# A change to a kernel

A Trainium2 kernel in raw Bass. Each change is traced through the code before it is run; then its result is given, and at the end why.

## The inputs

From the reference program:

~~~python
D_MODEL = 1024
BATCH = 1
SEQ = 2048
DEPTH = 1
EXPAND = 2
D_MIX = EXPAND * D_MODEL
D_CONV = D_MIX // 2
D_GMLP = D_MIX - D_CONV
CONV_GROUPS = 8
CONV_GROUP_DIM = D_CONV // CONV_GROUPS
GMLP_HEADS = 8
GMLP_HEAD_DIM = D_GMLP // GMLP_HEADS
CONV_WIDTH = 31
CONV_HALF = CONV_WIDTH // 2
CHUNK = 128
EPS = 1e-6
D_IN = 3 * D_CONV + 3 * D_GMLP
SPLITS = (D_CONV, 2 * D_CONV, 3 * D_CONV, 3 * D_CONV + D_GMLP, 3 * D_CONV + 2 * D_GMLP)
_first_inputs = first_inputs
_narrow_inputs = first_inputs
D_MIX_2 = D_MODEL
HYENA_WIDTH = D_MIX_2 // 2
POOL_WIDTH = D_MIX_2 - HYENA_WIDTH
HYENA_ORDER = 2
N_DIRECTIONS = 2
SHORT_CONV = 3
FILTER_EMB = 33
FILTER_BANDS = (FILTER_EMB - 1) // 2
FILTER_HIDDEN = 64
FAST_DECAY_PCT = 0.3
SLOW_DECAY_PCT = 1.5
DECAY_TARGET = 1e-2
POOL_WINDOWS = (2, 4, 8, 16)
POOL_GROUP = POOL_WIDTH // len(POOL_WINDOWS)
HYENA_IN = (HYENA_ORDER + 1) * HYENA_WIDTH
PROJ_WIDTH = HYENA_IN + HYENA_WIDTH + 2 * POOL_WIDTH
GRID_W = 64
ATT_HEADS = 8
def setup_inputs(seed=0):
    out = dict(first_inputs(seed))
    for name, value in second_inputs(seed + 1).items():
        if name != "x":
            out[name + "_2"] = value
    for name, value in third_inputs(seed + 2).items():
        if name != "x":
            out[name + "_3"] = value
    return out
def setup_inputs(seed=0):
    import zlib
    import numpy as np
    out = dict(_drawn_inputs(seed))
    spreads = {}
    factors = {'b_out_3': 8.0}
    for name, (base, spread) in spreads.items():
        noise = np.random.default_rng([zlib.crc32(name.encode()), seed]).standard_normal(out[name].shape)
        drawn = base * np.exp(spread * noise) if base else spread * noise
        out[name] = __import__('jax').numpy.asarray(drawn.astype(out[name].dtype))
    for name, factor in factors.items():
        out[name] = (out[name] * factor).astype(out[name].dtype)
    return out
~~~

## The kernel

This version passes the check below. Parts that the changes do not touch are left out, as marked.

~~~python
import math
from contextlib import ExitStack
import numpy as np
import concourse.bass as bass
from concourse import mybir
F32 = mybir.dt.float32
F32R = mybir.dt.float32r
ACT = mybir.ActivationFunctionType
ALU = mybir.AluOpType
AXX = mybir.AxisListType.X
S_LEN = 2048
D = 1024
EPS = 1e-6
TWO_PI = 2 * math.pi
MAGIC = 12582912.0
class K:
    pass
class Sig:
    def __init__(self, c, sem, step, n):
        self.c, self.sem, self.step, self.n, self.at = c, sem, step, n, {}
    def up(self, ev):
        self.n[0] += self.step
        if self.c.counting:
            assert ev not in self.at, ev
            self.at[ev] = self.n[0]
        assert self.at[ev] == self.n[0], ev
        return self.sem, self.step
# ... lines 28 to 31 left out
    def end(self):
        return self.sem, max(self.at.values(), default=0)
class Count:
    def wait_ge(self, sem, value):
        return self
    def then_inc(self, sem, value):
        return self
# ... lines 39 to 43 left out
class Banks:
    def __init__(self, c, banks):
        self.c, self.banks = c, banks
        self.restart()
        self.bank, self.before = {}, {}
    def restart(self):
        self.n, self.held = 0, {}
    def take(self, key):
        b = self.n % len(self.banks)
        self.n += 1
        self.before[key] = self.held.get(b)
        self.held[b] = key
        self.bank[key] = b
        return self.banks[b]
    def __getitem__(self, key):
        return self.banks[self.bank[key]]
def make_context(nc, ctx, A):
    c = K()
    c.nc, c.A, c.counting = nc, A, True
    c.sigs, c.more_banks = [], []
    def sig(name, on=None, step=1):
        if on is None:
            s = Sig(c, ctx.enter_context(nc.semaphore(name)), step, [0])
        else:
            s = Sig(c, on.sem, step, on.n)
        c.sigs.append(s)
        return s
    def dsig(name, on=None):
        return sig(name, on, 16)
    c.sig, c.dsig = sig, dsig
# ... lines 74 to 78 left out
    c.banks = Banks(c, c.P)
    c.top = 0
    def take(n):
        c.top += n
        assert c.top <= 1330
        return c.top - n
    c.take = take
    def view(name, off, *dims, r=False):
        n = 1
        for d in dims:
            n *= d
        assert off + n <= c.NF, (name, off, dims)
        v = nc.alloc_sbuf_tensor_at(name, [128, n], F32R if r else F32, offset=base + 4 * off, align_bytes=4)[:, :]
        if len(dims) == 2:
            return v.rearrange("p (a b) -> p a b", b=dims[1])
        if len(dims) == 3:
            return v.rearrange("p (a b c) -> p a b c", b=dims[1], c=dims[2])
        return v
    c.view = view
# ... lines 98 to 103 left out
    c.R0 = 1330
# ... lines 105 to 111 left out
    c.GD = nc.dram_tensor("g_tiles", (24, 128, S_LEN), F32, kind="Internal").ap()
    c.const_ld, c.const_ms = dsig("const_ld"), sig("const_ms")
    c.by_act, c.by_dve = sig("bank_read_by_act"), sig("bank_read_by_dve")
# ... lines 115 to 119 left out
    c.ost_out = [dsig(f"ost_out{i}") for i in range(4)]
# ... lines 121 to 124 left out
def take_bank(e, c, key, banks=None):
    banks = banks or c.banks
    p = banks.take(key)
    before = banks.before[key]
    if before is not None:
        e.wait_ge(*emptied(c, before))
    return p
# ... lines 132 to 138 left out
        self.H = c.view(f"wsplit_{blk}", off + 2048, ring, 2048, r=True)
# ... lines 140 to 175 left out
        tb, j = i // 4, (i % 4) * 128
# ... lines 177 to 184 left out
def out_half(e, c, p, KT, yh, yl, WO, h, before=None):
# ... lines 186 to 197 left out
def transform_constants():
# ... lines 199 to 224 left out
    wx = np.zeros((128, 32, 3, 2, 32))
    wi = np.zeros((2, 2, 32, 32, 2, 2, 32))
# ... lines 227 to 257 left out
    sg = np.ones((128, 1))
    sg[0:64] = -1.0
    k["k_sg"] = sg
    L = S_LEN
# ... lines 262 to 268 left out
    tb = np.stack([2048 - n - 32 * i for n in range(32)])
# ... lines 270 to 324 left out
def b1_layout(c):
    L = c.b1 = K()
    R0, R2, view, take = c.R0, c.R2, c.view, c.take
    param_cols(c)
    L.ss, L.rstd = view("b1_ss", take(16), 16), view("b1_rstd", take(16), 16)
    L.ms, L.cs = view("b1_ms", take(16), 16), view("b1_cs", take(8), 8)
    L.rows = [view(f"b1_x{i}", R0 + 3 * 8192 + i * 1024, 1024) for i in range(8)] + \
             [view(f"b1_x{8 + i}", R2 + 10240 + i * 1024, 1024) for i in range(8)]
    L.wa = view("w_ada", R0, 6, 8, 512)
# ... lines 334 to 336 left out
    L.W = Stream(c, 1, R2, 4, tiles, lambda n: 2 if n > 40 and n % 2 else 1)
    L.srow = view("ada_row", R2 + 2048, 2048)
    L.grow, L.brow = view("gate_row_sb", R2 + 4096, 1024), view("gate_bias", R2 + 5120, 1024)
    L.tmp = view("ht_tmp", R2 + 6144, 4, 512)
    L.junk = view("b1_junk", R2 + 6144, 1024)
    L.praw = view("par_raw", R2 + 8192, 4, 128)
    o = R2 + 10240
    L.AP = [view("conv_in0", o, 2080), view("conv_in1", o + 2080, 2080)]
    L.CV = view("conv_acc", o + 4160, 2048)
    L.sgt = view("b1_sig", o + 6208, 2, 512)
    L.ost = view("b1_ost", o + 7232, 2, 512)
    L.bst = view("v_stats", take(384), 16, 24)
    L.mv, L.rs = view("v_mv", take(32), 16, 2), view("v_rs", take(16), 16)
    L.s2 = view("x1_ss", take(32), 2, 16)
    L.WO = view("wo1", R0, 16, 2048, r=True)
    L.woraw = view("wo1_raw", R2 + 12288, 4, 1024)
    L.LD = view("o1_ld", R2, 4, 1024)
    L.fg, L.gate = view("final_g", R2 + 4096, 1024), view("gate_b", R2 + 5120, 1024)
    L.BT, L.wsT = view("sg_bias", R2 + 6144, 8, 128), view("w_s_t", R2 + 7168, 8, 128)
    p = [R2 + 8192, R2 + 12288]
    L.yh = [view(f"o1_yh{q}", p[q], 2, 1024, r=True) for q in range(2)]
    L.yl = [view(f"o1_yl{q}", p[q] + 2048, 2, 1024, r=True) for q in range(2)]
    L.sq = [view(f"o1_sq{q}", p[q] + 1024, 1024) for q in range(2)]
    L.red = [view(f"o1_red{q}", p[q] + 3072, 256) for q in range(2)]
    L.mu = [view(f"o1_mu{q}", p[q] + 3328, 128) for q in range(2)]
    L.rsd = [view(f"o1_rsd{q}", p[q] + 3456, 128) for q in range(2)]
    L.X, L.T = view("o1_x", R2 + 16384, 1024), view("o1_t", R2 + 17408, 1024)
    L.GR = c.nc.dram_tensor("gate_row", (1024,), F32, kind="Internal").ap()
    L.VR = c.nc.dram_tensor("v_rows", (S_LEN, D), F32, kind="Internal").ap()
    L.slots, n = [], 0
    for ch in range(8):
        L.slots += [("w", n), ("w", n + 1)]
        for tb in range(4):
# ... lines 370 to 374 left out
        for tb in range(4):
# ... lines 376 to 381 left out
    L.conv, jobs = {}, []
    for at, s in enumerate(L.slots):
        many = {"glu": 4, "a": 4, "gate": 4, "bg": 2, "u": 2, "v": 6, "conv": 62}.get(s[0], 0)
        L.conv[at], jobs = jobs[:many], jobs[many:]
        if s[0] == "conv":
            jobs = [(s[1], h, j) for h in range(2) for j in range(31)]
    L.conv_rest = jobs
    L.ostr, L.sgr, L.sg_user = {}, {}, {}
# ... lines 390 to 397 left out
    L.ost_at = {n: s for s, n in L.ostr.items()}
    sig, dsig = c.sig, c.dsig
    L.par_zero, L.par_ld, L.par_tr = sig("par_zero"), dsig("par_ld"), sig("par_turned")
    L.x_ld = [dsig(f"x_ld{q}") for q in range(4)]
    L.ost_out = [dsig(f"b1_out{q}", L.x_ld[q]) for q in range(2)]
    L.wa_ld = [dsig(f"w_ada_ld{q}") for q in range(2)]
    L.brow_ld = dsig("gate_bias_ld")
    L.stat, L.scaled = sig("b1_row_stats"), sig("b1_rows_scaled")
    L.ada, L.ms_done = sig("ada_done"), sig("ada_shift_scale")
    L.gate_st = dsig("gate_row_st")
    L.pads = sig("conv_pads")
    L.conv_step = sig("conv_step")
    L.cv_out = [dsig(f"conv_out{h}") for h in range(2)]
    L.bn = sig("v_stats_done")
    L.wo_ld = [dsig(f"wo_ld{r}") for r in range(4)]
    L.wo_hi, L.wo_lo_dve, L.wo_lo_pool = sig("wo_hi"), sig("wo_lo_dve"), sig("wo_lo_pool")
    c.wo_ld, c.wo_hi, c.wo_lo_dve, c.wo_lo_pool = L.wo_ld, L.wo_hi, L.wo_lo_dve, L.wo_lo_pool
    L.mv_done, L.o_ld, L.c_ld = sig("v_mean_var"), [dsig(f"o1_ld{q}") for q in range(4)], dsig("o1_const_ld")
    L.o_act, L.o_dve, L.o_pool, L.o_pe = sig("o1_act"), sig("o1_dve"), sig("o1_pool"), sig("o1_pe")
    L.xin, L.x1_st = dsig("o1_x_ld"), dsig("x1_st")
def b1_sp(e, c):
    L, A = c.b1, c.A
# ... lines 420 to 432 left out
        for ch, h, j in steps:
# ... lines 434 to 453 left out
    L = c.b1
# ... lines 455 to 458 left out
    L = c.b1
# ... lines 460 to 481 left out
    L = c.b1
# ... lines 483 to 485 left out
    L, A, col = c.b1, c.A, c.col
# ... lines 487 to 504 left out
        e.activation(L.junk, L.rows[i], ACT.Square, accum_out=L.ss[:, i:i + 1]).then_inc(*L.stat.up(("sq", i)))
# ... lines 506 to 510 left out
    for tb in range(4):
# ... lines 512 to 532 left out
        elif s[0] in ("glu", "bg"):
# ... lines 534 to 541 left out
        elif s[0] in ("gate", "v"):
# ... lines 543 to 569 left out
    L = c.b1
    if r >= 2:
        e.wait_ge(*L.ost_out[r % 2][1, r - 2])
        before = L.ost_at[r - 2]
# ... lines 574 to 576 left out
    L = c.b1
    e.wait_ge(*L.wo_ld[k % 4][1, k])
    e.activation(L.WO[:, k, 0:1024], L.woraw[:, k % 4, :], ACT.Copy).then_inc(*L.wo_hi.up((1, k)))
def b1_out_act(e, c):
    L, A = c.b1, c.A
# ... lines 582 to 629 left out
        e.activation(L.T, L.X, ACT.Square, accum_out=s).then_inc(*L.o_act.up(("xsq", i)))
# ... lines 631 to 634 left out
        e.activation(L.T, L.X, ACT.Square, accum_out=L.s2[:, 1, i:i + 1]).then_inc(*L.o_act.up(("x1sq", i)))
# ... lines 636 to 638 left out
    L, col = c.b1, c.col
# ... lines 640 to 655 left out
    for tb in range(4):
# ... lines 657 to 676 left out
        for ch, h, j in steps:
# ... lines 678 to 718 left out
    L = c.b1
# ... lines 720 to 722 left out
    L = c.b1
# ... lines 724 to 769 left out
            e.scalar_tensor_tensor(vb[:, h * 128:(h + 1) * 128], c.banks["sp", i, g][:, j * 128:(j + 1) * 128], lgc[:, h:h + 1],
                                   L.BT[:, h, :], ALU.mult, ALU.add).then_inc(*done)
# ... lines 772 to 799 left out
    L = c.b1
    for tb in range(4):
# ... lines 802 to 836 left out
    L = c.b1
# ... lines 838 to 856 left out
    for tb in range(4):
# ... lines 858 to 933 left out
    for tb in range(4):
# ... lines 935 to 941 left out
def b2_layout(c):
    L = c.b2 = K()
    R0, R2, view, sig, dsig = c.R0, c.R2, c.view, c.sig, c.dsig
# ... lines 945 to 948 left out
    o = R2 + 8192
    L.rows = view("b2_rows", o, 8, 1024)
# ... lines 951 to 957 stand in the diff
        nonlocal n
        L.slots.append(("w", n))
# ... lines 960 to 968 left out
    for q in range(1, 4):
        tile("zh", q)
# ... lines 971 to 976 stand in the diff
    L.slots.append(("turn", 11))
# ... lines 978 to 981 left out
    B = c.b1
    L.pw_ld, L.ec_ld = dsig("pool_w_ld", B.wa_ld[0]), dsig("edge_ld", B.wa_ld[1])
    L.scaled = sig("b2_rows_scaled", B.scaled)
# ... lines 985 to 990 stand in the diff
    L.WO, L.woraw = [view(f"wo2_{k}", a, 2048, r=True) for k, a in enumerate(at_w)], [view(f"wo2_raw{k}", a, 2048) for k, a in enumerate(at_w)]
    L.ZT, L.YP = [view("y2_z0", R0 + 14336, 2, 2048), view("y2_z1", R0 + 22528, 2, 2048)], [view("y2_p0", R0 + 36864, 2, 2048), view("y2_p1", R0 + 6144, 2, 2048)]
    L.UT = [view("y2_u0", R0 + 18432, 2, 2048), view("y2_u1", R0 + 43008, 2, 2048)]
    L.yh, L.yl = [view(f"o2_yh{q}", R0 + 26624 + 2048 * q, 1024, r=True) for q in range(2)], [view(f"o2_yl{q}", R0 + 27648 + 2048 * q, 1024, r=True) for q in range(2)]
# ... lines 995 to 1001 left out
def o2_signals(c):
    L, B, H = c.b2, c.b1, c.hy
# ... lines 1004 to 1009 left out
def b1_done(c):
    L = c.b1
    return [L.o_pe["out", 15, 1], L.o_act["rstd2", 1], L.o_dve["x1", 15], L.o_pool["x", 15], L.x1_st[15]]
# ... lines 1013 to 1019 stand in the diff
        e.wait_ge(*s)
    L.W.load(e, 0)
    L.W.load(e, 1)
    ht_load(e, c, 2, c.X1, lambda i: c.b1.x1_st[15], L.rows, range(0, 16, 2))
    e.dma_start(L.pw[:, :, :], A["pool_w_2"][0].rearrange("g c d -> c g d")).then_inc(*L.pw_ld.up(0))
    e.wait_ge(*c.rows_tr[2, 31])
    e.dma_start(L.ec[:, :, :], A["k_ec"].partition_broadcast(128)).then_inc(*L.ec_ld.up(0))
    for s in L.slots:
# ... lines 1028 to 1030 left out
        elif s[0] == "zp":
            kind, n, g, tb = s
            r = L.ostr[s]
            e.wait_ge(*c.by_dve["pw", g, tb])
            e.dma_start(c.Y[4 + g][:, tb * 512:(tb + 1) * 512], L.ost[:, r % 4, :]).then_inc(*c.ost_out[r % 4].up((2, r)))
        elif s[0] == "zh":
# ... lines 1037 to 1039 left out
            e.dma_start(c.GD[q][:, tb * 512:(tb + 1) * 512], L.ost[:, r % 4, :]).then_inc(*c.ost_out[r % 4].up((2, r)))
        elif s[0] == "turn":
# ... lines 1042 to 1047 stand in the diff
    L, pre = c.b2, c.col("pre_norm_g_2")
    for s in b1_done(c):
        e.wait_ge(*s)
    ht_load(e, c, 2, c.X1, lambda i: c.b1.x1_st[15], L.rows, range(1, 8, 2))
# ... lines 1052 to 1058 left out
    for s in L.slots:
# ... lines 1060 to 1063 left out
        elif s[0] == "u":
            kind, n, g, tb = s
            e.wait_ge(*c.proj[2, n, tb])
            if tb == 0:
                if g >= 2:
                    e.wait_ge(*L.mixed[g - 2, 3])
# ... lines 1070 to 1072 left out
        elif s[0] in ("zp", "zh"):
# ... lines 1074 to 1076 left out
            if r >= 4:
                e.wait_ge(*c.ost_out[r % 4][2, r - 4])
            e.activation(L.ost[:, r % 4, :], c.banks[s][:, :], ACT.Silu).then_inc(*c.by_act.up(s))
        elif s[0] == "p":
            kind, n, q, tb = s
            e.wait_ge(*c.proj[2, n, tb])
# ... lines 1083 to 1088 stand in the diff
                e.wait_ge(*L.st_out[n - 1])
            for jg in range(4):
                e.wait_ge(*L.turned[n, jg] if jg < 3 else L.turned[n])
                e.activation(L.ST[:, 512 * jg:512 * jg + 512], c.banks["turn", n, jg][:, :], ACT.Copy).then_inc(*c.by_act.up(("turn", n, jg)))
    for s in b2_projected(c):
        e.wait_ge(*s)
def b2_dve(e, c):
# ... lines 1096 to 1098 left out
    for tb in range(4):
# ... lines 1100 to 1103 left out
        for k in range(8):
            n = 8 * tb + k
# ... lines 1106 to 1111 stand in the diff
        if s[0] == "pool":
            g = s[1]
# ... lines 1114 to 1120 left out
            if g:
                e.wait_ge(*L.pool_step[g - 1, "end"])
            e.tensor_tensor(L.B[2][:, 1:2064], u[:, 0:2063], u[:, 1:2064], ALU.add).then_inc(*L.pool_step.up((g, 0)))
            cur, nxt, lo, hi, d = L.B[2], L.B[3], 1, 2063, 1
            for m in range(g):
# ... lines 1126 to 1128 left out
                cur, nxt, lo, hi, d = nxt, cur, lo + d, hi - d, 2 * d
            e.wait_ge(*L.pool_step[g, g])
            e.tensor_tensor(cur[:, 8:16], cur[:, 8:16], L.ec[:, g, 0:8], ALU.mult).then_inc(*L.pool_step.up((g, "lo")))
            e.tensor_tensor(cur[:, 2048:2056], cur[:, 2048:2056], L.ec[:, g, 8:16], ALU.mult).then_inc(*L.pool_step.up((g, "hi")))
            e.wait_ge(*L.pool_step[g, "hi"])
            e.scalar_tensor_tensor(u[:, 8:2056], cur[:, 8:2056], 1.0 / w, u[:, 8:2056], ALU.mult, ALU.subtract) \
                .then_inc(*L.pool_step.up((g, "end")))
        elif s[0] == "zp":
            kind, n, g, tb = s
            r = L.ostr[s]
            e.wait_ge(*L.mixed[g, tb])
# ... lines 1140 to 1145 stand in the diff
            e.wait_ge(*c.by_act["p", 12 + n, n, 3])
            if n:
                e.wait_ge(*L.turned[n - 1])
                e.wait_ge(*L.taps[n - 1, 2])
            else:
                e.wait_ge(*L.pool_step[3, "end"])
# ... lines 1152 to 1160 left out
def b2_pool(e, c):
# ... lines 1162 to 1168 left out
    for s in L.slots:
        if s[0] == "w":
            for n in L.W.todo[s[1]]:
                L.W.low(e, n)
# ... lines 1173 to 1178 stand in the diff
    for s in b2_projected(c):
        e.wait_ge(*s)
def b2_pe(e, c):
# ... lines 1182 to 1186 left out
    for s in L.slots:
        if s[0] in ("u", "zh", "p", "zp"):
# ... lines 1189 to 1194 left out
            if kind == "zp":
                p = take_bank(e, c, ("pw", g, tb))
# ... lines 1197 to 1202 stand in the diff
            for jg in range(4):
                p = take_bank(e, c, ("turn", n, jg))
# ... lines 1205 to 1210 left out
JOBS = [(0, 0), (0, 1), (1, 0), (1, 1), (0, 2), (0, 3), (1, 2), (1, 3)]
def hy_layout(c):
# ... lines 1213 to 1215 left out
    def al(n):
        o[0] += n
        return o[0] - n
    L.G = view("hy_g", al(2048), 32, 64)
    L.KT, L.AK = view("hy_kt", al(4096), 32, 128), view("hy_ak", al(4096), 32, 128)
    L.KR, L.KI = view("hy_kr", al(4096), 32, 128), view("hy_ki", al(4096), 32, 128)
    L.AD, L.DD, L.T2 = view("hy_ad", al(4096), 32, 128), view("hy_dd", al(4096), 32, 128), view("hy_t2", al(4096), 32, 128)
    L.WX, L.WI = view("hy_wx", al(6144), 32, 192), view("hy_wi", al(4096), 32, 128)
# ... lines 1224 to 1236 stand in the diff
    L.a_st, L.a_ld = dsig("a_shuffle_st", B.x_ld[1]), [dsig(f"a_shuffle_ld{g}") for g in range(4)]
    L.b_st, L.b_ld = dsig("b_shuffle_st", B.x_ld[2]), [dsig(f"b_shuffle_ld{g}") for g in range(4)]
    L.dup1, L.dup2, L.kfix = dsig("k_dup_re", B.par_ld), dsig("k_dup_im", B.cv_out[1]), sig("k_fixed")
    L.u_ld, L.g_ld, L.y_st = [dsig(f"hy_u_ld{r}") for r in range(2)], dsig("hy_gate_ld"), [dsig("hy_y_st0", B.x_ld[3]), dsig("hy_y_st1", B.x1_st)]
# ... lines 1241 to 1261 stand in the diff
    f("dshuffle", 0)
    f("kspec", 0)
    for i in range(8):
# ... lines 1265 to 1271 left out
            f("dshuffle", i + 1)
            f("kspec", i + 1)
# ... lines 1274 to 1286 stand in the diff
        if name == "kgen":
            for g in range(8):
                n = 8 * i + g
                if n >= 2:
# ... lines 1291 to 1305 stand in the diff
            e.wait_ge(*L.a_st[i, 3])
            for g in range(4):
# ... lines 1308 to 1321 left out
        elif name == "ainv":
            if i:
                e.wait_ge(*c.by_dve["ai", i - 1, 3])
            e.dma_start(L.GT[:, :], c.GD[8 + 4 * (od + 1) + ch]).then_inc(*L.g_ld.up(i))
# ... lines 1326 to 1344 stand in the diff
                e.wait_ge(*L.b_st[i - 2, 3])
            elif i == 1:
# ... lines 1347 to 1351 left out
    def phase(name, i):
        od, ch = JOBS[i]
        cs = slice(ch * 128, (ch + 1) * 128)
        if name == "kgen":
            if i:
                e.wait_ge(*L.dr_add[i - 1])
            e.dma_start(L.dr[0:1, :], A["hyena_d_2"][0, od:od + 1, cs]).then_inc(*L.dr_ld.up(i))
            ak_free(i, "kgen")
            for g in range(8):
                e.wait_ge(*L.pe["wk", i, g])
                e.activation(flat(L.AK[:, 4 * g:4 * g + 4, :]), c.banks["wk", i, g][:, :], ACT.Copy).then_inc(*c.by_act.up(("wk", i, g)))
# ... lines 1363 to 1369 left out
        elif name == "da":
            if i:
                e.wait_ge(*L.a_st[i - 1, 3])
            for e_ in range(2):
                for jg in (1, 3):
                    n2 = 16 * e_ + 4 * jg
                    e.wait_ge(*L.pe["da", i, e_, jg])
                    e.activation(flat(L.AD[:, n2:n2 + 4, :]), c.banks["da", i, e_, jg][:, :], ACT.Copy).then_inc(*c.by_act.up(("da", i, e_, jg)))
        elif name == "dshuffle":
# ... lines 1379 to 1382 left out
            for g in range(4):
                e_, jg = g // 2, 2 * (g % 2)
                e.wait_ge(*c.by_dve["da", i, e_, jg])
                e.wait_ge(*c.by_act["da", i, e_, jg + 1])
                e.dma_start(rows[:, 8 * g:8 * g + 8, :], L.AD[:, 8 * g:8 * g + 8, :]).then_inc(*L.a_st.up((i, g)))
        elif name == "kspec":
            if i:
                e.wait_ge(*L.prod[i - 1, 7])
            for g in range(8):
                e.wait_ge(*L.pe["ks", i, g])
                p = c.banks["ks", i, g]
                e.activation(flat(L.KR[0:64, 4 * g:4 * g + 4, :]), p[0:64, :], ACT.Copy).then_inc(*L.kr.up((i, g)))
                e.activation(flat(L.KI[64:128, 4 * g:4 * g + 4, :]), p[64:128, :], ACT.Copy).then_inc(*c.by_act.up(("ks", i, g)))
            e.wait_ge(*L.kr[i, 7])
            e.dma_start(L.KR[64:128, :, :], L.KR[0:64, :, :]).then_inc(*L.dup1.up(i))
        elif name == "binv":
            ak_free(i, "binv")
            for g in range(8):
                e.wait_ge(*L.pe["binv", i, g])
                e.activation(flat(L.AK[:, 4 * g:4 * g + 4, :]), c.banks["bi", i, g][:, :], ACT.Copy).then_inc(*c.by_act.up(("bi", i, g)))
# ... lines 1403 to 1408 left out
        elif name == "ainv" and od == 1 and ch < 2:
            e.wait_ge(*c.by_dve["ai", i, 3])
            e.dma_start(c.GD[4 + ch], L.U[:, i % 2, :]).then_inc(*L.y_st[ch % 2].up(i))
# ... lines 1412 to 1441 stand in the diff
            if i:
                e.wait_ge(*L.pe["ks", i - 1, 7])
            for g in range(8):
# ... lines 1445 to 1449 left out
                if g == 0:
                    e.wait_ge(*c.by_dve["kg", i, 0])
                    e.wait_ge(*L.dr_ld[i])
                    e.tensor_tensor(L.KT[0:1, 0, :], L.KT[0:1, 0, :], L.dr[0:1, :], ALU.add).then_inc(*L.dr_add.up(i))
        elif name == "da":
            if i:
                e.wait_ge(*L.a_st[i - 1, 3])
            for e_ in range(2):
                for jg in (0, 2):
                    n2 = 16 * e_ + 4 * jg
                    e.wait_ge(*L.pe["da", i, e_, jg])
                    e.tensor_copy(flat(L.AD[:, n2:n2 + 4, :]), c.banks["da", i, e_, jg][:, :]).then_inc(*c.by_dve.up(("da", i, e_, jg)))
# ... lines 1462 to 1468 left out
        elif name == "db":
            e.wait_ge(*L.kfix[i, 2])
            for g in range(8):
# ... lines 1472 to 1474 left out
                e.scalar_tensor_tensor(ki, c.banks["db2", i, g][:, :], L.sg[:, 0:1], ki, ALU.mult, ALU.mult).then_inc(*c.by_dve.up(("db2", i, g)))
        elif name == "ainv":
# ... lines 1477 to 1479 left out
            if od == 0:
                e.wait_ge(*L.pe["da", i, 1, 3])
            for jg in range(4):
                js = slice(jg * 512, (jg + 1) * 512)
                e.wait_ge(*L.pe["ainv", i, jg])
                e.tensor_tensor(L.U[:, i % 2, js], c.banks["ai", i, jg][:, :], L.GT[:, js], ALU.mult).then_inc(*c.by_dve.up(("ai", i, jg)))
# ... lines 1486 to 1494 stand in the diff
                e.wait_ge(*c.by_dve["db2", i, g])
                e.tensor_tensor(flat(L.DD[:, 4 * g:4 * g + 4, :]), flat(L.KR[:, 4 * g:4 * g + 4, :]), flat(L.KI[:, 4 * g:4 * g + 4, :]),
                                ALU.add).then_inc(*L.prod.up((i, g)))
# ... lines 1498 to 1514 stand in the diff
        if name == "kgen":
            for g in range(8):
                p = take_bank(e, c, ("kg", i, g))
# ... lines 1518 to 1522 left out
            for g in range(8):
                p = take_bank(e, c, ("wk", i, g))
                e.wait_ge(*(c.by_dve["kg", i, g] if g else L.dr_add[i]))
                e.matmul(p[:, :], L.WK, flat(L.KT[:, 4 * g:4 * g + 4, :]), start=True, stop=True).then_inc(*L.pe.up(("wk", i, g)))
        elif name == "kspec":
# ... lines 1528 to 1533 stand in the diff
        elif name == "da":
            if od == 0:
                e.wait_ge(*L.u_ld[i % 2][i])
            else:
                e.wait_ge(*c.by_dve["ai", i - 2, 3])
            for e_ in range(2):
                for jg in range(4):
                    p = take_bank(e, c, ("da", i, e_, jg))
                    e.matmul(p[:, :], L.WA[:, e_, :], L.U[:, i % 2, jg * 512:(jg + 1) * 512], start=True, stop=True) \
                        .then_inc(*L.pe.up(("da", i, e_, jg)))
        elif name == "db":
            for g in range(8):
# ... lines 1546 to 1548 left out
                for j in range(4):
                    bk, ps = 4 * g + j, slice(j * 128, (j + 1) * 128)
                    e.matmul(p1[:, ps], L.WX[:, bk, 0:128], L.DD[:, bk, :], start=True, stop=True)
                    t = e.matmul(p2[:, ps], L.WX[:, bk, 64:192], L.DD[:, bk, :], start=True, stop=True)
                t.then_inc(*L.pe.up(("db", i, g)))
        elif name == "binv":
# ... lines 1555 to 1560 stand in the diff
                t.then_inc(*L.pe.up(("binv", i, g)))
        elif name == "ainv":
# ... lines 1563 to 1571 left out
def o2_early_loads(e, c):
    L, H, A = c.b2, c.hy, c.A
    def weights(k):
        e.dma_start(L.woraw[k][:, 1024:2048], A["w_out_2"][0][k * 128:(k + 1) * 128, :]).then_inc(*L.wo_ld[k].up(k))
    e.wait_ge(*H.pe["ks", 7, 7])
    for k in range(3):
        weights(k)
    e.wait_ge(*H.pe["db", 7, 7])
    for k in range(3, 6):
        weights(k)
    e.wait_ge(*H.a_st[7, 3])
    for q in range(2):
        e.wait_ge(*H.y_st[q].end())
        e.dma_start(L.UT[0][:, q, :], c.GD[4 + q]).then_inc(*L.u_ld.up(q))
    e.wait_ge(*H.prod[7, 7])
    for k in range(6, 8):
        weights(k)
    for q in range(2):
        e.dma_start(L.ZT[0][:, q, :], c.GD[q]).then_inc(*L.z_ld[0].up(q))
    e.wait_ge(*H.pe["binv", 7, 7])
    for q in range(2):
        e.dma_start(L.ZT[1][:, q, :], c.GD[2 + q]).then_inc(*L.z_ld[1].up(q))
# ... lines 1594 to 1605 left out
def o2_sp(e, c):
    L, H, A = c.b2, c.hy, c.A
# ... lines 1608 to 1612 left out
    def x_ld(i):
# ... lines 1614 to 1750 left out
def o2_pe(e, c):
    L = c.b2
    def turn(i):
# ... lines 1754 to 1792 left out
def b3_layout(c):
    L = c.b3 = K()
    view, sig, dsig, R0 = c.view, c.sig, c.dsig, c.R0
    at = [R0]
    def al(n):
        at[0] += n
        return at[0] - n
# ... lines 1800 to 1835 left out
    def dram(name, *shape):
        return c.nc.dram_tensor(name, shape, F32, kind="Internal").ap()
# ... lines 1838 to 1845 left out
    H, B1, B2 = c.hy, c.b1, c.b2
# ... lines 1847 to 1867 left out
def b3_order(L):
# ... lines 1869 to 1871 left out
    def after(s, *step):
        post.setdefault(s, []).append(step)
# ... lines 1874 to 2003 left out
    c0 = 150
    for n in range(16):
        s = c0 + n
        after(c0 if n < 4 else c0 + 4 if n < 10 else c0 + 6 if n < 12 else c0 + 10 if n < 14 else c0 + 12, "ch_ld", n)
        after(s + 1, "chain", n)
        after(s + 2, "ch_o", n)
        after(s + 3, "fin", n)
# ... lines 2011 to 2017 stand in the diff
        before(s - 1, "y_split", i)
        after(s - 3, "x_ld", i)
        after(s, "o", i, 0)
        after(s + 1, "o", i, 1)
        after(s + 2, "o_end", i)
        after(s + 3, "o_st", i)
# ... lines 2024 to 2030 stand in the diff
            L.order += [("turn_x", 4 * (s // 36) + j) for j in range(4)]
# ... lines 2032 to 2071 left out
def b3_sp(e, c):
    L, A = c.b3, c.A
# ... lines 2074 to 2076 left out
    def ld(n):
# ... lines 2078 to 2124 left out
    def visit_values(v, g):
# ... lines 2126 to 2129 left out
        for j in range(4):
            src = c.VA[256 * g:256 * (g + 1), cs].rearrange("(r x) n -> r x n", x=64)[:, COL0[j]:COL0[j] + 32, :]
            e.dma_start(L.V[:, s, 4 * (g - g0) + j, :], src).then_inc(*L.v_ld[s].up((v, g, j)))
    def bias_ld(pr):
# ... lines 2134 to 2137 left out
        for h in range(2):
            for a in range(4):
                for pat in range(3):
                    src = bass.AP(L.RD.tensor, ((2 * pr + h) * 15 + a) * 128 + 48 - 8 * pat, [[1, 16], [128, 12], [1, 32]])
# ... lines 2142 to 2419 left out
def b3_dve(e, c):
# ... lines 2421 to 2425 left out
    for d, nm in enumerate(("lb_fwd_logits_3", "lb_bwd_logits_3")):
        l, a = c.col(nm), 32 * d
        m, e0, e1, lo = (L.lbv[:, a + 4 * i:a + 4 * i + 4] for i in range(4))
# ... lines 2429 to 2487 left out
    def element(n):
# ... lines 2489 to 2506 left out
        end = v3(bb, 128)[:, :, 127:128].to_broadcast([128, 2, 128])
# ... lines 2508 to 2516 left out
    def state(n):
# ... lines 2518 to 2532 left out
    def bias(pr):
# ... lines 2534 to 2543 left out
    for s in L.order:
# ... lines 2545 to 2581 left out
        elif k == "qk":
# ... lines 2583 to 2591 left out
            e.scalar_tensor_tensor(x, L.ab["qk", m][:, 0:128 * len(gs)], 64 ** -0.5, L.BT[:, v % 2, bs], ALU.mult, ALU.add).then_inc(*c.by_dve.up(("qk", m)))
            e.wait_ge(*c.by_dve["qk", m])
# ... lines 2594 to 2601 left out
        elif k == "att_o":
# ... lines 2603 to 2605 left out
            e.wait_ge(*L.a_pe["val", m])
            e.wait_ge(*L.sg_ld[w % 2][w])
            if w >= 2:
                e.wait_ge(*L.y_st[w % 2][w - 2])
# ... lines 2610 to 2616 left out
        elif k == "ch_o":
            n = s[1]
            e.wait_ge(*L.ch_pe[n])
            e.wait_ge(*L.ch_ld[chain_buffer(n)][n, "gate"])
            o = L.CB[chain_buffer(n)][:, 2, :]
            e.tensor_tensor(o, o, L.cb["chain", n][:, :], ALU.add).then_inc(*c.by_dve.up(("chain", n)))
        elif k == "fin2":
            for n in (s[1] - 1, s[1]):
                hd, yo = n % 4, L.CB[chain_buffer(n)][:, 2, :]
                e.wait_ge(*L.fin_a[n, "rs"])
# ... lines 2627 to 2633 stand in the diff
            i = s[1]
            e.wait_ge(*L.o_act["hi", i])
            y, raw = L.Y2[y_buffer(i)], L.Y2raw[y_buffer(i)]
            e.tensor_tensor(y[:, 1024:2048], raw[:, 1024:2048], y[:, 0:1024], ALU.subtract).then_inc(*L.o_dve.up(("lo", i)))
        elif k == "o":
# ... lines 2639 to 2641 left out
            e.wait_ge(*L.o_pool["bias", i])
            e.scalar_tensor_tensor(X[:, sl], X[:, sl], 2.0 ** 0.25, L.pb["out", 3, i, h][:, :], ALU.mult, ALU.add).then_inc(*c.by_dve.up(("out", 3, i, h)))
        elif k == "o_end":
# ... lines 2645 to 2653 left out
            e.scalar_tensor_tensor(X, X, st[:, 12:13], L.lg, ALU.subtract, ALU.mult).then_inc(*L.o_dve.up(("c", i)))
# ... lines 2655 to 2661 left out
def chain_state(e, c, n, tb, hd):
    L = c.b3
    e.wait_ge(*L.ch_ld[chain_buffer(n)][n, "gate"])
# ... lines 2665 to 2718 left out
def b3_pe(e, c):
# ... lines 2720 to 2781 left out
    def state(n):
# ... lines 2783 to 2811 left out
    def values(m):
# ... lines 2813 to 2976 left out
def kernel(**inputs):
# ... lines 2978 to 2985 left out
    for name, a in arrays.items():
        A[name[3:]] = nc.dram_tensor(name, a.shape, mybir.dt.from_np(a.dtype), kind="ExternalInput").ap()
# ... lines 2988 to 2991 left out
~~~

## The check

Each version is built for the chip and then run in the instruction-level simulator with its race detector on. The run must end, and the outputs must be finite and agree with the reference within bounds. A version can fail by a data race, a semaphore race, a deadlock, NaN or inf, wrong values, a read of memory that it has not written, or a refusal by the build. The simulator fills memory that was never written with NaN and refuses most reads of bytes that still belong to an earlier tile.

## Change 1, to the kernel above

~~~diff
--- before.py
+++ after.py
@@ -951,7 +951,11 @@
     L.B = [view(f"b2_b{i}", o + 2064 * i, 2064) for i in range(4)]
     L.ost = view("b2_ost", o + 8256, 4, 512)
     L.ec = view("edge_counts", o + 10304, 4, 16)
-    L.pw = view("pool_w", c.take(512), 4, 128)
+    at_pw = c.take(512)
+    L.pw = view("pool_w", at_pw, 4, 128)
+    L.WF, L.Z, L.H = view("mlp_w", o + 8256, 3, 128), view("mlp_z", o + 8640, 512), view("mlp_h", o + 9152, 512)
+    L.V, L.Q, L.fc = view("mlp_v", o + 9664, 512), view("mlp_q", at_pw, 512), view("mlp_fc", o + 10304, 8)
+    L.GG = c.nc.dram_tensor("filter_hidden", (128, S_LEN), F32, kind="Internal").ap()
     L.slots = []
     n = 0
     def tile(kind, *key):
@@ -971,6 +975,10 @@
     L.slots.append(("short",))
     for q in range(12):
         tile("p", q)
+        if q == 6:
+            L.slots.insert(-2, ("mlp", 6))
+        if q < 11:
+            L.slots.append(("mlp", q + (q > 5)))
         if q:
             L.slots.append(("turn", q - 1))
         L.slots.append(("taps", q))
@@ -985,6 +993,8 @@
     L.pads, L.pool_step, L.taps = sig("b2_pads", B.pads), sig("pool_step"), sig("taps")
     L.mixed, L.turned = sig("pool_mixed", B.par_tr), sig("time_turned")
     L.st_out = dsig("time_out", B.cv_out[0])
+    L.zero, L.m_ld, L.z_ld0, L.g_st = sig("mlp_zero"), dsig("mlp_ld"), dsig("mlp_z_ld", B.wa_ld[0]), dsig("hidden_st", B.par_ld)
+    L.mlp_pe, L.mlp_dve, L.mlp_act = sig("mlp_pe"), sig("mlp_dve"), sig("mlp_act")
     L.TT, L.ST = L.B[2][:, 0:2048], L.B[3][:, 0:2048]
     o = R0 + 49929
     at_w = [R0, R0 + 2048, R0 + 4096, R0 + 30720, R0 + 32768, R0 + 34816, R0 + 10240, R0 + 12288]
@@ -1013,7 +1023,17 @@
 def b2_projected(c):
     L = c.b2
     return [L.turned[11], c.by_act["turn", 11, 3], L.taps[11, 2], c.w_lo[2, 23], L.st_out[11]] + \
-        [c.ost_out[r % 4][2, r] for r in range(28, 32)]
+        [c.ost_out[r % 4][2, r] for r in range(28, 32)] + [L.g_st[3]]
+def mlp_loads(c):
+    L, A = c.b2, c.A
+    out = []
+    for h in range(2):
+        out.append((L.WF[33 * h:33 * h + 33, 0, 64 * h:64 * h + 64], A["filt_w1_2"][0]))
+        out.append((L.WF[64 * h:64 * h + 64, 1, 64 * h:64 * h + 64], A["filt_w2_2"][0]))
+        out.append((L.WF[64 * h:64 * h + 64, 2, 64 * h:64 * h + 64], A["filt_w3_2"][0]))
+        for q, nm in enumerate(("filt_freq_2", "filt_b1_2", "filt_b2_2", "filt_b3_2")):
+            out.append((L.fc[64 * h:64 * h + 64, q:q + 1], A[nm].rearrange("l n -> n l")))
+    return out
 def b2_sp(e, c):
     L, A = c.b2, c.A
     for s in b1_done(c):
@@ -1042,6 +1062,17 @@
             n = s[1]
             e.wait_ge(*c.by_act["turn", n, 3])
             e.dma_start(c.GD[8 + n], L.ST).then_inc(*L.st_out.up(n))
+        elif s[0] == "short":
+            for r in range(28, 32):
+                e.wait_ge(*c.ost_out[r % 4][2, r])
+            e.dma_start(L.Z[0:66, :], A["k_z"][:, 0:512]).then_inc(*L.z_ld0.up(0))
+            e.wait_ge(*L.zero[0])
+            for n, (dst, src) in enumerate(mlp_loads(c)):
+                e.dma_start(dst, src, allow_slow_non_contiguous=True).then_inc(*L.m_ld.up(n))
+        elif s[0] == "mlp" and s[1] % 3 == 1 and s[1] < 9:
+            m = s[1] // 3
+            e.wait_ge(*L.mlp_pe[3 * m])
+            e.dma_start(L.Z[0:66, :], A["k_z"][:, (m + 1) * 512:(m + 2) * 512]).then_inc(*L.z_ld0.up(m + 1))
     for s in b2_projected(c):
         e.wait_ge(*s)
 def b2_act(e, c):
@@ -1083,6 +1114,15 @@
             if tb == 0:
                 e.wait_ge(*(L.taps[q - 2, 2] if q >= 2 else L.pads["short", 3]))
             e.activation(L.B[q % 2][:, 1 + tb * 512:1 + (tb + 1) * 512], c.banks[s][:, :], ACT.Copy).then_inc(*c.by_act.up(s))
+        elif s[0] == "mlp":
+            m, layer = s[1] // 3, s[1] % 3
+            e.wait_ge(*L.mlp_dve[s[1], "clip"])
+            if layer == 0 and m:
+                e.wait_ge(*L.g_st[m - 1])
+            e.activation(L.H, L.V, ACT.Sin).then_inc(*L.mlp_act.up(s[1]))
+            if layer == 2:
+                e.wait_ge(*L.mlp_act[s[1]])
+                e.dma_start(L.GG[:, m * 512:(m + 1) * 512], L.H).then_inc(*L.g_st.up(m))
         elif s[0] == "turn":
             n = s[1]
             if n:
@@ -1106,6 +1146,10 @@
             e.wait_ge(*c.ht_hi[2, n])
             e.scalar_tensor_tensor(c.HL[tb][:, k, :], c.banks["ht", 2, n][:, :], pre[:, k:k + 1], c.HH[tb][:, k, :],
                                    ALU.mult, ALU.subtract).then_inc(*c.by_dve.up(("ht", 2, n)))
+    fc = L.fc
+    hi = float(np.float32(6.28125))
+    mid = float(np.float32(TWO_PI - 6.28125))
+    lo = float(np.float32(TWO_PI - 6.28125 - float(np.float32(TWO_PI - 6.28125))))
     ps = c.col("pool_scale_2")
     cb2, cw2 = c.col("conv_b_2"), c.col("conv_w_2")
     for s in L.slots:
@@ -1140,6 +1184,27 @@
             e.wait_ge(*c.by_act[s])
             e.scalar_tensor_tensor(L.ost[:, r % 4, :], c.banks["pw", g, tb][:, :], ps[:, g:g + 1], L.ost[:, r % 4, :], ALU.mult, ALU.mult) \
                 .then_inc(*c.by_dve.up(("pw", g, tb)))
+        elif s[0] == "mlp":
+            u, layer, d, q = s[1], s[1] % 3, L.V, L.Q
+            if u == 0:
+                e.wait_ge(*L.mixed[3, 3])
+                e.wait_ge(*L.m_ld.end())
+                e.tensor_scalar(fc[:, 4:7], fc[:, 1:4], fc[:, 0:1], None, ALU.mult).then_inc(*L.mlp_dve.up("fb"))
+                e.wait_ge(*L.mlp_dve["fb"])
+            else:
+                e.wait_ge(*L.mlp_act[u - 1])
+            e.wait_ge(*L.mlp_pe[u])
+            e.tensor_scalar(d, c.banks["mlp", u][:, :], fc[:, 0:1], fc[:, 4 + layer:5 + layer], ALU.mult, ALU.add) \
+                .then_inc(*c.by_dve.up(("mlp", u)))
+            e.wait_ge(*c.by_dve["mlp", u])
+            e.tensor_scalar(q, d, 1.0 / TWO_PI, MAGIC, ALU.mult, ALU.add).then_inc(*L.mlp_dve.up((u, "turns")))
+            e.wait_ge(*L.mlp_dve[u, "turns"])
+            e.tensor_scalar(q, q, MAGIC, None, ALU.subtract).then_inc(*L.mlp_dve.up((u, "whole")))
+            e.wait_ge(*L.mlp_dve[u, "whole"])
+            for m, v in enumerate((hi, mid, lo)):
+                e.scalar_tensor_tensor(d, q, -v, d, ALU.mult, ALU.add).then_inc(*L.mlp_dve.up((u, m)))
+                e.wait_ge(*L.mlp_dve[u, m])
+            e.tensor_scalar(d, d, 3.1415925, -3.1415925, ALU.min, ALU.max).then_inc(*L.mlp_dve.up((u, "clip")))
         elif s[0] == "taps":
             n = s[1]
             p = L.B[n % 2]
@@ -1173,6 +1238,9 @@
         elif s[0] == "short":
             e.wait_ge(*L.mixed[3, 3])
             e.wait_ge(*L.pool_step[3, "end"])
+            for r in range(28, 32):
+                e.wait_ge(*c.ost_out[r % 4][2, r])
+            e.memset(L.WF[:, :, :], 0.0).then_inc(*L.zero.up(0))
             for q in range(2):
                 for h, (a, b) in enumerate(((0, 1), (2049, 2052))):
                     e.memset(L.B[q][:, a:b], 0.0).then_inc(*L.pads.up(("short", 2 * q + h)))
@@ -1197,6 +1265,14 @@
                 e.wait_ge(*L.pool_step[g, "end"])
                 e.matmul(p[:, :], L.pw[:, g, :], L.B[g % 2][:, 8 + tb * 512:8 + (tb + 1) * 512], start=True, stop=True) \
                     .then_inc(*L.mixed.up((g, tb)))
+        elif s[0] == "mlp":
+            u, layer = s[1], s[1] % 3
+            p = take_bank(e, c, ("mlp", u))
+            if u == 0:
+                e.wait_ge(*L.m_ld.end())
+            kk = 128 if layer else 66
+            e.wait_ge(*(L.mlp_act[u - 1] if layer else L.z_ld0[u // 3]))
+            e.matmul(p[:, :], L.WF[0:kk, layer, :], (L.H if layer else L.Z)[0:kk, :], start=True, stop=True).then_inc(*L.mlp_pe.up(u))
         elif s[0] == "turn":
             n = s[1]
             tv = L.TT.rearrange("p (n j) -> p n j", j=16)
@@ -1224,13 +1300,9 @@
     L.WP, L.DEC = view("hy_wp", al(1024), 2, 512), view("hy_dec", al(1024), 2, 512)
     L.U, L.GT = view("hy_u", al(4096), 2, 2048), view("hy_gate", al(2048), 2048)
     L.WK, L.WA, L.WAI = view("hy_wk", al(128), 128), view("hy_wa", al(256), 2, 128), view("hy_wai", al(256), 2, 128)
-    L.dr, L.sg, L.fc = view("hy_d", al(128), 128), view("hy_sign", al(1), 1), view("hy_fc", al(8), 8)
-    L.Z = view("mlp_z", c.R0 + 2048, 2048)
-    L.H = [view("mlp_h0", c.R0 + 6144, 2048), view("mlp_h1", c.R0 + 10240, 2048)]
-    L.Q, L.WF = view("mlp_q", c.R0 + 14336, 2048), view("mlp_w", c.R0 + 18432, 3, 128)
+    L.dr, L.sg = view("hy_d", al(128), 128), view("hy_sign", al(1), 1)
     L.SH = [c.nc.dram_tensor(f"sh{i}", (32, 128, 128), F32, kind="Internal").ap() for i in range(3)]
-    L.zero, L.ld, L.big = sig("mlp_zero"), dsig("mlp_ld"), dsig("hy_big_ld")
-    L.mlp_pe, L.mlp_dve, L.mlp_act = sig("mlp_pe"), sig("mlp_dve"), sig("mlp_act")
+    L.gen_ld, L.ld, L.wx_ld, L.wi_ld = dsig("hy_gen_ld", c.b2.m_ld), dsig("hy_const_ld", c.b1.par_ld), dsig("hy_big_ld"), dsig("hy_wi_ld", c.b1.cv_out[1])
     L.dr_ld, L.dec_ld, L.dr_add = dsig("hy_d_ld"), [dsig(f"hy_dec_ld{r}") for r in range(2)], sig("hy_d_added")
     B = c.b1
     L.k_st, L.k_ld = dsig("k_shuffle_st", B.x_ld[0]), [dsig(f"k_shuffle_ld{g}", B.o_ld[g]) for g in range(4)]
@@ -1241,21 +1313,6 @@
     L.pe, L.kr, L.prod = sig("hy_pe"), sig("hy_kr_done"), sig("hy_product")
 def flat(v):
     return v.rearrange("p a b -> p (a b)")
-def hy_loads(c):
-    L, A = c.hy, c.A
-    out = [(L.Z[0:66, :], A["k_z"])]
-    for h in range(2):
-        out.append((L.WF[33 * h:33 * h + 33, 0, 64 * h:64 * h + 64], A["filt_w1_2"][0]))
-        out.append((L.WF[64 * h:64 * h + 64, 1, 64 * h:64 * h + 64], A["filt_w2_2"][0]))
-        out.append((L.WF[64 * h:64 * h + 64, 2, 64 * h:64 * h + 64], A["filt_w3_2"][0]))
-        for q, nm in enumerate(("filt_freq_2", "filt_b1_2", "filt_b2_2", "filt_b3_2")):
-            out.append((L.fc[64 * h:64 * h + 64, q:q + 1], A[nm].rearrange("l n -> n l")))
-        out.append((L.WP[64 * h:64 * h + 64, :, :],
-                    A["filt_w_out_2"][0].rearrange("k (o d n) -> k o d n", o=2, d=2)[:, :, h, :]))
-    return out + [(L.WK, A["k_wk"]), (flat(L.WA), A["k_wa"]), (flat(L.WAI), A["k_wai"]), (L.sg, A["k_sg"])]
-def hy_mlp_done(c):
-    L = c.hy
-    return [L.mlp_act[2, 3], L.big["wi"]]
 def hy_phases(f):
     f("kgen", 0)
     f("da", 0)
@@ -1274,13 +1331,14 @@
         f("ainv", i)
 def hy_sp(e, c):
     L, A = c.hy, c.A
-    e.wait_ge(*L.zero[0])
-    for n, (dst, src) in enumerate(hy_loads(c)):
-        if n % 2 == 0:
-            e.dma_start(dst, src, allow_slow_non_contiguous=True).then_inc(*L.ld.up(("sp", n)))
-    e.dma_start(flat(L.WX[:, :, :]), A["k_wx"]).then_inc(*L.big.up("wx"))
-    for s in hy_mlp_done(c):
-        e.wait_ge(*s)
+    e.dma_start(flat(L.G[:, :, :]), c.b2.GG).then_inc(*L.gen_ld.up("g"))
+    for h in range(2):
+        e.dma_start(L.WP[64 * h:64 * h + 64, :, :], A["filt_w_out_2"][0].rearrange("k (o d n) -> k o d n", o=2, d=2)[:, :, h, :]) \
+            .then_inc(*L.gen_ld.up(("wp", h)))
+    def u_load(i):
+        if i >= 2:
+            e.wait_ge(*L.y_st[JOBS[i - 2][1] % 2][i - 2])
+        e.dma_start(L.U[:, i % 2, :], c.GD[8 + JOBS[i][1]]).then_inc(*L.u_ld[i % 2].up(i))
     def phase(name, i):
         od, ch = JOBS[i]
         cs = slice(ch * 128, (ch + 1) * 128)
@@ -1291,15 +1349,15 @@
                     e.wait_ge(*c.by_dve["kg", (n - 2) // 8, (n - 2) % 8])
                 e.dma_start(L.DEC[:, n % 2, :].rearrange("p (a b) -> p a b", b=128), A["k_dec"][:, 4 * g:4 * g + 4, cs]) \
                     .then_inc(*L.dec_ld[n % 2].up(n))
+                if n == 1:
+                    u_load(0)
             e.wait_ge(*L.pe["wk", i, 7])
             e.wait_ge(*L.k_st[i, 3])
             for g in range(4):
                 e.dma_start(L.KT[:, 8 * g:8 * g + 8, :], L.SH[0][8 * g:8 * g + 8, :, :].rearrange("b q n -> q b n")) \
                     .then_inc(*L.k_ld[g].up(i))
-        elif name == "da" and od == 0:
-            if i >= 2:
-                e.wait_ge(*L.y_st[JOBS[i - 2][1] % 2][i - 2])
-            e.dma_start(L.U[:, i % 2, :], c.GD[8 + ch]).then_inc(*L.u_ld[i % 2].up(i))
+        elif name == "da" and od == 0 and i:
+            u_load(i)
         elif name == "dshuffle":
             if i:
                 e.wait_ge(*L.pe["binv", i - 1, 7])
@@ -1326,19 +1384,10 @@
     hy_phases(phase)
 def hy_act(e, c):
     L, A = c.hy, c.A
-    e.wait_ge(*L.zero[0])
-    for n, (dst, src) in enumerate(hy_loads(c)):
-        if n % 2:
-            e.dma_start(dst, src, allow_slow_non_contiguous=True).then_inc(*L.ld.up(("act", n)))
-    e.dma_start(flat(L.WI[:, :, :]), A["k_wi"]).then_inc(*L.big.up("wi"))
-    for layer in range(3):
-        for tb in range(4):
-            d = L.H[layer % 2][:, tb * 512:(tb + 1) * 512]
-            out = d if layer < 2 else flat(L.G[:, tb * 8:(tb + 1) * 8, :])
-            e.wait_ge(*L.mlp_dve[layer, tb, "clip"])
-            e.activation(out, d, ACT.Sin).then_inc(*L.mlp_act.up((layer, tb)))
-    for s in hy_mlp_done(c):
-        e.wait_ge(*s)
+    for n, (dst, src) in enumerate([(L.WK, A["k_wk"]), (flat(L.WA), A["k_wa"]), (flat(L.WAI), A["k_wai"]), (L.sg, A["k_sg"])]):
+        e.dma_start(dst, src).then_inc(*L.ld.up(n))
+    e.dma_start(flat(L.WX[:, :, :]), A["k_wx"]).then_inc(*L.wx_ld.up(0))
+    e.dma_start(flat(L.WI[:, :, :]), A["k_wi"]).then_inc(*L.wi_ld.up(0))
     def ak_free(i, name):
         if name == "kgen":
             if i >= 2:
@@ -1412,30 +1461,6 @@
     hy_phases(phase)
 def hy_dve(e, c):
     L = c.hy
-    fc = L.fc
-    e.wait_ge(*L.ld.end())
-    e.tensor_scalar(fc[:, 4:7], fc[:, 1:4], fc[:, 0:1], None, ALU.mult).then_inc(*L.mlp_dve.up("fb"))
-    e.wait_ge(*L.mlp_dve["fb"])
-    hi = float(np.float32(6.28125))
-    mid = float(np.float32(TWO_PI - 6.28125))
-    lo = float(np.float32(TWO_PI - 6.28125 - float(np.float32(TWO_PI - 6.28125))))
-    for layer in range(3):
-        for tb in range(4):
-            d, q = L.H[layer % 2][:, tb * 512:(tb + 1) * 512], L.Q[:, tb * 512:(tb + 1) * 512]
-            e.wait_ge(*L.mlp_pe[layer, tb])
-            e.tensor_scalar(d, c.banks["mlp", layer, tb][:, :], fc[:, 0:1], fc[:, 4 + layer:5 + layer], ALU.mult, ALU.add) \
-                .then_inc(*c.by_dve.up(("mlp", layer, tb)))
-            e.wait_ge(*c.by_dve["mlp", layer, tb])
-            e.tensor_scalar(q, d, 1.0 / TWO_PI, MAGIC, ALU.mult, ALU.add).then_inc(*L.mlp_dve.up((layer, tb, "turns")))
-            e.wait_ge(*L.mlp_dve[layer, tb, "turns"])
-            e.tensor_scalar(q, q, MAGIC, None, ALU.subtract).then_inc(*L.mlp_dve.up((layer, tb, "whole")))
-            e.wait_ge(*L.mlp_dve[layer, tb, "whole"])
-            for m, v in enumerate((hi, mid, lo)):
-                e.scalar_tensor_tensor(d, q, -v, d, ALU.mult, ALU.add).then_inc(*L.mlp_dve.up((layer, tb, m)))
-                e.wait_ge(*L.mlp_dve[layer, tb, m])
-            e.tensor_scalar(d, d, 3.1415925, -3.1415925, ALU.min, ALU.max).then_inc(*L.mlp_dve.up((layer, tb, "clip")))
-    for s in hy_mlp_done(c):
-        e.wait_ge(*s)
     def phase(name, i):
         od, ch = JOBS[i]
         if name == "kgen":
@@ -1486,9 +1511,6 @@
     hy_phases(phase)
 def hy_pool(e, c):
     L = c.hy
-    e.memset(L.WF[:, :, :], 0.0).then_inc(*L.zero.up(0))
-    for s in hy_mlp_done(c):
-        e.wait_ge(*s)
     def phase(name, i):
         if name == "db":
             for g in range(8):
@@ -1498,17 +1520,8 @@
     hy_phases(phase)
 def hy_pe(e, c):
     L = c.hy
+    e.wait_ge(*L.gen_ld.end())
     e.wait_ge(*L.ld.end())
-    for layer in range(3):
-        for tb in range(4):
-            p = take_bank(e, c, ("mlp", layer, tb))
-            if layer:
-                e.wait_ge(*L.mlp_act[layer - 1, 3])
-            src = L.H[(layer - 1) % 2] if layer else L.Z
-            kk = 128 if layer else 66
-            e.matmul(p[:, :], L.WF[0:kk, layer, :], src[0:kk, tb * 512:(tb + 1) * 512], start=True, stop=True).then_inc(*L.mlp_pe.up((layer, tb)))
-    for s in hy_mlp_done(c):
-        e.wait_ge(*s)
     def phase(name, i):
         od, ch = JOBS[i]
         cs = slice(ch * 128, (ch + 1) * 128)
@@ -1528,6 +1541,8 @@
             for g in range(8):
                 p = take_bank(e, c, ("ks", i, g))
                 e.wait_ge(*L.k_ld[g // 2][i])
+                if i == 0 and g == 0:
+                    e.wait_ge(*L.wx_ld[0])
                 for j in range(4):
                     t = e.matmul(p[:, j * 128:(j + 1) * 128], L.WX[:, 4 * g + j, 0:128], L.KT[:, 4 * g + j, :], start=True, stop=True)
                 t.then_inc(*L.pe.up(("ks", i, g)))
@@ -1555,6 +1570,8 @@
             for g in range(8):
                 p = take_bank(e, c, ("bi", i, g))
                 e.wait_ge(*L.prod[i, g])
+                if i == 0 and g == 0:
+                    e.wait_ge(*L.wi_ld[0])
                 for j in range(4):
                     bk = 4 * g + j
                     t = e.matmul(p[:, j * 128:(j + 1) * 128], L.WI[:, bk, :], L.DD[:, bk, :], start=True, stop=True)
@@ -2011,7 +2028,8 @@
         if n % 2:
             after(s + 4, "fin2", n)
     o0 = c0 + 11
-    after(o0 - 3, "o_const")
+    after(c0 + 1, "o_const")
+    after(o0 - 4, "o_scale")
     for i in range(16):
         s = o0 + 2 * i
         after(s - 4, "y_ld", i)
@@ -2024,7 +2042,7 @@
     end = max(max(pre), max(post)) + 1
     L.order = []
     rank = {"split": 0, "log": 1, "div": 2, "el": 3, "sg": 4, "y_split": 5, "att_o": 1.5,
-            "ld": 0, "val": 1, "turn": 2, "qk": 3, "bias": 4, "out": 0.3, "state": 0.4, "prod": 3.5, "ch_o": 8, "chain": 9, "o": 10, "o_end": 11, "y_ld": 23, "o_st": 24, "x_ld": 25, "ch_ld": 26, "values": 27}
+            "ld": 0, "val": 1, "turn": 2, "qk": 3, "bias": 4, "out": 0.3, "state": 0.4, "prod": 3.5, "ch_o": 8, "chain": 9, "o": 10, "o_end": 11, "fin": 19, "y_ld": 23, "o_st": 24, "x_ld": 25, "ch_ld": 26, "values": 27}
     for s in range(end):
         L.order += sorted(pre.get(s, []), key=lambda x: rank.get(x[0], 20))
         if s in L.begin:
@@ -2627,7 +2645,7 @@
                 e.scalar_tensor_tensor(yo, yo, gain[:, hd:hd + 1], L.NF[:, n % 4, :], ALU.mult, ALU.mult).then_inc(*L.fin_d.up((n, 0)))
                 e.wait_ge(*L.fin_d[n, 0])
                 e.tensor_tensor(yo, yo, L.CB[chain_buffer(n)][:, 3, :], ALU.mult).then_inc(*L.fin_d.up((n, 1)))
-        elif k == "o_const":
+        elif k == "o_scale":
             e.wait_ge(*L.c3_ld["ln_bias_3"])
             e.tensor_scalar(L.bo, L.bo, 2.0 ** -0.25, None, ALU.mult).then_inc(*L.o_dve.up("bias"))
         elif k == "y_split":
~~~

### Trace

1. Hunks in order.
 - `b2_layout`: `WF`, `Z`, `H`, `V`, `fc` are laid over `ost` and `ec`, `Q` over `pool_w`; DRAM `GG` is new.
 - Slots: twelve `("mlp", u)` entries among the `p` tiles.
 - Signals: `zero`, `m_ld`, `z_ld0` (on `wa_ld[0]`), `g_st` (on `par_ld`), `mlp_pe/dve/act`.
 - `b2_projected` gains `g_st[3]`; `mlp_loads` is new.
 - SP, ACT, DVE and PE gain mlp branches; Pool's `short` branch gains waits and the `WF` memset.
 - `hy_layout`: MLP buffers go; `gen_ld` on `m_ld`, `ld` on `par_ld`, `wx_ld` new, `wi_ld` on `cv_out[1]`.
 - `hy_*`: the MLP and `hy_mlp_done` go; `G` is loaded from `GG`; `U` for job 0 is loaded earlier; PE gains waits on `wx_ld`, `wi_ld`.
 - `b3`: `o_const` moves to `c0 + 1`, `o_scale` is new, rank `fin` becomes 19.

2. Space. `ost` is o+8256 to o+10304. `WF` ends at 8640, `Z` at 9152, `H` at 9664, `V` at 10176, all inside. `fc` takes 8 words of `ec`. `Q` has 512 words, as `pool_w` has. No growth.

3. Are the old contents finished? Pool waits `mixed[3, 3]`, `pool_step[3, "end"]` and `ost_out` 28 to 31 before `memset(L.WF...)`. SP waits the same stores before loading `Z`, and `zero[0]` before loading `WF` and `fc`, so `ec` has had its last pool read. DVE waits `mixed[3, 3]` before writing `Q`. `V` and `H` are written only downstream of `mlp_pe[0]`, which follows `m_ld`. Covered.

4. Units by hand. q=0..5 append 0..5; q=6 inserts 6 and appends 7; q=7..10 append 8..11. Each u occurs once. u=0: PE waits `m_ld.end()` and `z_ld0[0]` and reads 66 rows: two 33-row blocks, columns 0:64 and 64:128 by the memset zeros. The layer 1 and 2 blocks are diagonal also. u=4 (m=1, layer 1): PE waits `mlp_act[3]` and reads `H`; DVE waits `mlp_act[3]` and `mlp_pe[4]`; ACT overwrites `H` after the clip, hence after that matmul. u=11: ACT waits its own Sine through `mlp_act[11]`, then stores chunk 3. `H` is rewritten at layer 0 only after `g_st[m - 1]`.

5. `Z` reloads occur at slots 1, 4, 7, after `mlp_pe[0]`, `[3]`, `[6]`, with chunks 1, 2, 3. Each u=3m waits its own `z_ld0[m]`, and the next load is issued only after that matmul, so one load is in flight. Could units deadlock? Each unit needs only earlier slots of other engines, or PE then DVE then ACT in the same slot. No cycle in the printed lines. The bank key `("mlp", u)` gets its `by_dve` event; `emptied` is left out.

6. Operands: DVE reads one PSUM input with SBUF scalars, ACT reads SBUF, PE output is 512 fp32, one bank. Each DVE step waits its predecessor. Legal.

7. `hy` start. SP passes `b2_projected` with `g_st[3]` before reading `GG`, so all four stores have landed. `gen_ld` continues `m_ld`'s count on SP, whose earlier increments were consumed by PE. `ld` continues `par_ld` on ACT after `g_st[3]`; `dup1`, also ACT, comes after PE's ks work, which follows `ld.end()`. Those two reuses hold.

8. `wi_ld` is `dsig("hy_wi_ld", c.b1.cv_out[1])`, and `dup2` is `dsig("k_dup_im", B.cv_out[1])`. Which engine issues `dup2`? The ACT `kspec` branch is printed whole and issues only `dup1`; the Pool phase has only `db`. The `dup2` DMA itself is among left-out lines; SP's lines 1308 to 1321 are the fitting place. `wi_ld` is issued by ACT: `e.dma_start(flat(L.WI[:, :, :]), A["k_wi"]).then_inc(*L.wi_ld.up(0))`.

9. Which gets the lower value? `Sig.up` gives values in tracing order from the shared `n`. The removed code shows that order: `big.up("wx")` on SP and `big.up("wi")` on ACT, with everyone waiting only `L.big["wi"]` for both, so SP is counted before ACT. With base b, SP's eight `dup2` events then get b+16 to b+128, and `wi_ld[0]` gets b+144.

10. Run it. ACT issues WI at the start of `hy`, with nothing afterwards waiting on it until PE's binv. `kspec` 0 waits only `wx_ld`. `dup2[0]` asks for b+16, and the WI load alone supplies 16. The Trainium skill's DMA page warns that two DMAs in flight on one semaphore can fill each other's count, so a wait can pass before its own DMA has landed; it asks for one semaphore per in-flight slot. Here two queues increment it. The consumer of `dup2[0]` (the `kfix` work, its lines left out, closed in `db` by `kfix[i, 2]`) can start on WI's increments with the duplicate of `KI` unlanded.

11. Does PE's wait rescue it? At binv 0 PE waits `wi_ld[0]` = b+144. By then only WI and `dup2[0]` can have arrived, b+32. SP's dshuffle 1 waits `L.pe["binv", 0, 7]`, which is behind that wait, and later `kspec` phases follow it. PE would stop there for ever. That is a second consequence of the same line, but later in the run: binv 0 follows `prod`, `db` and `kfix` of job 0.

12. Could the opposite count save it? If ACT counted first, `dup2[0]` would be b+32 and would need both DMAs, and binv 0 would follow. The old `big["wi"]` wait contradicts that order, so the rescue does not stand.

13. Remaining places. `u_load(0)` reads `GD[8]` after `st_out[11]`; `U` is free at that point by the same barrier. `wx_ld` is its own semaphore. In `b3` the early `o_const` loads depend on a left-out layout; `o_scale` still waits `c3_ld["ln_bias_3"]` and precedes o0 by four steps.

14. Weighing: the reuse of `cv_out[1]` by ACT's WI load and SP's `dup2` makes the `dup2[0]` wait likely reachable by either DMA. That is met first, before the stall at binv 0. A semaphore race is forecast, with deadlock as the next likely report; the chief uncertainty is the left-out `dup2` issue line.

Verdict before the run: it fails with a semaphore race (chance of passing: 14 in 100).

### Result

The version failed with a data race.

~~~text
RaceCondition: Single-core race (core 0)
WRITE(hy_ki_175) without proper synchronization with prior op READ(hy_ki_175) that updates conv_out1 to 160, but this WRITE only waited on conv_out1 >= 144. The prior op is SDMA packets on HWDGE queue of SP (qSPDynamicHW) engines 0,1,2,3,4,5,6,7,8,9,10,11,12,13,14,15 (#286 on engine 0).
Prior Instruction I-25607 :  SP DMACopy wait:S[bank_read_by_act]>=298 out=[dt.float32@hy_ki_175_set:[[4096, 64], [1, 4096]]] in=[dt.float32@hy_ki_175_set+262144:[[4096, 64], [1, 4096]]] queue=qSPDynamicHW mode=Copy oob_is_err=True cce_op=AluOpType.bypass single_packet=False ant_dge_precooked=False  update:S[conv_out1]+=16
Current Instruction I-36786 : DVE Memset wait:S[k_fixed]>=1 out=[dt.float32@hy_ki_175_set+262144:[[4096, 1], [1, 128]]] mode=Const constant=0  update:S[k_fixed]++1
~~~

## Trying a fix

Steps 8 to 10 found this: `wi_ld` shares `conv_out1` with `dup2`. The SP copy inside `hy_ki_175` brings the count to 160, while the DVE Memset's side waited for only 144, which the WI load can supply. Step 11's wait at binv 0 shares the fault.

~~~diff
--- before.py
+++ after.py
@@ -1303,5 +1303,6 @@
     L.dr, L.sg = view("hy_d", al(128), 128), view("hy_sign", al(1), 1)
     L.SH = [c.nc.dram_tensor(f"sh{i}", (32, 128, 128), F32, kind="Internal").ap() for i in range(3)]
-    L.gen_ld, L.ld, L.wx_ld, L.wi_ld = dsig("hy_gen_ld", c.b2.m_ld), dsig("hy_const_ld", c.b1.par_ld), dsig("hy_big_ld"), dsig("hy_wi_ld", c.b1.cv_out[1])
+    L.gen_ld, L.ld, L.wx_ld = dsig("hy_gen_ld", c.b2.m_ld), dsig("hy_const_ld", c.b1.par_ld), dsig("hy_big_ld")
+    L.wi_ld = dsig("hy_wi_ld", L.wx_ld)
     L.dr_ld, L.dec_ld, L.dr_add = dsig("hy_d_ld"), [dsig(f"hy_dec_ld{r}") for r in range(2)], sig("hy_d_added")
     B = c.b1
@@ -1543,5 +1544,5 @@
                 e.wait_ge(*L.k_ld[g // 2][i])
                 if i == 0 and g == 0:
-                    e.wait_ge(*L.wx_ld[0])
+                    e.wait_ge(*L.wi_ld[0])
                 for j in range(4):
                     t = e.matmul(p[:, j * 128:(j + 1) * 128], L.WX[:, 4 * g + j, 0:128], L.KT[:, 4 * g + j, :], start=True, stop=True)
~~~

`conv_out1` now belongs to `dup2` alone in this phase. ACT counts WX to 16 and WI to 32 on `hy_big_ld`, and PE waits for 32 before kspec 0, so neither load can stand in for the other. No semaphore or space is added. WI is awaited earlier, without a cycle. The main risk is a later fault, for instance in the reordered `b3` steps, that this race hid. Chance of passing: 76 in 100.

The patched version passed the check.

The pass confirms that taking `WI` off `conv_out1` ends the reported race; the patched version was not run on a chip. The lines that issue `dup2` and the memset are left out; that `dup2` is the SP copy is read from the message, which shows that copy, its semaphore and the memset's wait. The patch cures the fault but orders more than needed: PE's kspec 0 reads `L.WX` alone, yet now waits for `WI` too. That gives up the change's later wait for `WI`, and leaves the `L.wi_ld[0]` wait at binv 0 redundant. A further semaphore for `WI` would keep both waits useful.

## Why change 1 failed

The deciding rule: on one semaphore, a DMA increment that a wait does not count must be ordered after the wait or after the increments that it counts, or it can fill the wait's count, as the WI load's did here. Before the change, `L.big` was `dsig("hy_big_ld")`, apart from `dup2`'s semaphore, and every engine waited for it before the phases.

A chip would be harmed: the early wait is real there, and by the printed order PE's `wi_ld[0]` would need 128 + 9 × 16 = 272 with only 160 reachable (hang not run).

The trace in hindsight. Steps 8 to 10 reached the real cause; step 14 named the wrong class. It forecast "A semaphore race" because it took the wait to be "reachable by either DMA". Yet step 10 had already written that the `kfix` work can start with the `KI` copy unlanded, which is an unordered access to one buffer, a data race in the check's own words. The step assumed without checking that the checker would object to the wait rather than to the memory behind it. The printed `kfix` name and `db`'s wait on `kfix[i, 2]` pointed to that memory.

Step 10 also stressed a late duplicate; the reported harm is the memset overwriting the copy's source.

The stall of PE at binv 0 (step 11) was not run. The patched version does not have it, since `wi_ld[0]` no longer counts `dup2`'s eight increments. Step 7's two reuses stand.

To carry over. When a DMA signal is moved onto an older semaphore, list every other signal on it and check each wait: an increment that the wait does not count must be ordered after the wait or after the increments that it counts. DMAs in flight together, from one queue or from several, are safe under a wait that counts them all, as `WX` and `WI` are in the patch. Check too that every increment a wait counts can arrive before it. Then ask which bytes the early wait exposes, because the checker may report that access instead of the semaphore.
